# A change to a kernel

A Trainium2 kernel in raw Bass. Each change is traced through the code before it is run; then its result is given, and at the end why.

## The inputs

From the reference program:

~~~python
D_MODEL = 1024
BATCH = 1
SEQ = 512
DEPTH = 1
N_HEADS = 8
QK_NOPE_DIM = 64
QK_ROPE_DIM = 32
QK_DIM = QK_NOPE_DIM + QK_ROPE_DIM
V_HEAD_DIM = 64
Q_LORA_RANK = 256
KV_LORA_RANK = 128
ROPE_THETA = 10000.0
Q_BLOCK = 128
ATTN_WIDTH = N_HEADS * V_HEAD_DIM
LRU_WIDTH = 512
LRU_BLOCKS = 4
LRU_BLOCK_DIM = LRU_WIDTH // LRU_BLOCKS
CONV_WIDTH = 4
CONV_LEFT = 2
LRU_C = 8.0
N_DIRS = 2
N_BRANCHES = 2
D_FF = -(-8 * D_MODEL // (3 * 256)) * 256
NORM_EPS = 1e-6
C_QA = Q_LORA_RANK
C_KVA = C_QA + KV_LORA_RANK
C_KR = C_KVA + QK_ROPE_DIM
C_LX = C_KR + LRU_WIDTH
C_LY = C_LX + LRU_WIDTH
D_IN = C_LY + N_BRANCHES * D_MODEL
kernel_name = 'hybrid_mla_rglru_encoder'
_drawn_inputs = setup_inputs
def setup_inputs(seed: int = 0) -> dict:
    key = jax.random.key(seed)
    ks = jax.random.split(key, 24)
    f32 = jnp.float32
    L = DEPTH
    def nrm(k, shape, fan_in):
        return jax.random.normal(k, shape, f32) * (fan_in ** -0.5)
    def gain(k, shape):
        return jnp.ones(shape, f32) + 0.01 * jax.random.normal(k, shape, f32)
    u = jax.random.uniform(ks[14], (L, N_DIRS, LRU_WIDTH), f32, 0.9, 0.999)
    a0 = u ** (1.0 / LRU_C)
    lru_lambda = jnp.log(a0) - jnp.log1p(-a0)
    return {
        'x': jax.random.normal(ks[0], (BATCH, SEQ, D_MODEL), f32),
        'norm1_g': gain(ks[1], (L, D_MODEL)),
        'w_in': nrm(ks[2], (L, D_MODEL, D_IN), D_MODEL),
        'q_a_norm_g': gain(ks[3], (L, Q_LORA_RANK)),
        'w_q_b': nrm(ks[4], (L, Q_LORA_RANK, N_HEADS * QK_DIM), Q_LORA_RANK),
        'kv_a_norm_g': gain(ks[5], (L, KV_LORA_RANK)),
        'w_kv_b': nrm(ks[6], (L, KV_LORA_RANK, N_HEADS * (QK_NOPE_DIM + V_HEAD_DIM)), KV_LORA_RANK),
        'w_o_attn': nrm(ks[7], (L, ATTN_WIDTH, D_MODEL), ATTN_WIDTH),
        'conv_w': nrm(ks[8], (L, CONV_WIDTH, LRU_WIDTH), CONV_WIDTH),
        'conv_b': 0.1 * jax.random.normal(ks[9], (L, LRU_WIDTH), f32),
        'w_rgate': nrm(ks[10], (L, N_DIRS, LRU_BLOCKS, LRU_BLOCK_DIM, LRU_BLOCK_DIM), LRU_BLOCK_DIM),
        'b_rgate': 0.1 * jax.random.normal(ks[11], (L, N_DIRS, LRU_BLOCKS, LRU_BLOCK_DIM), f32),
        'w_igate': nrm(ks[12], (L, N_DIRS, LRU_BLOCKS, LRU_BLOCK_DIM, LRU_BLOCK_DIM), LRU_BLOCK_DIM),
        'b_igate': 0.1 * jax.random.normal(ks[13], (L, N_DIRS, LRU_BLOCKS, LRU_BLOCK_DIM), f32),
        'lru_lambda': lru_lambda,
        'w_o_lru': nrm(ks[15], (L, LRU_WIDTH, D_MODEL), LRU_WIDTH),
        'w_out': nrm(ks[16], (L, D_MODEL, D_MODEL), D_MODEL),
        'norm2_g': gain(ks[17], (L, D_MODEL)),
        'w_ffn_gate': nrm(ks[18], (L, D_MODEL, D_FF), D_MODEL),
        'w_ffn_up': nrm(ks[19], (L, D_MODEL, D_FF), D_MODEL),
        'w_ffn_down': nrm(ks[20], (L, D_FF, D_MODEL), D_FF),
        'final_g': gain(ks[21], (D_MODEL,)),
    }
def setup_inputs(seed=0):
    import zlib
    import numpy as np
    out = dict(_drawn_inputs(seed))
    spreads = {}
    factors = {'norm1_g': 8.0,
     'q_a_norm_g': 30.83,
     'kv_a_norm_g': 27.721,
     'b_rgate': 7.751,
     'b_igate': 3.865,
     'norm2_g': 39.557,
     'final_g': 30.215}
    for name, (base, spread) in spreads.items():
        noise = np.random.default_rng([zlib.crc32(name.encode()), seed]).standard_normal(out[name].shape)
        drawn = base * np.exp(spread * noise) if base else spread * noise
        out[name] = __import__('jax').numpy.asarray(drawn.astype(out[name].dtype))
    for name, factor in factors.items():
        out[name] = (out[name] * factor).astype(out[name].dtype)
    return out
~~~

## The kernel

This version passes the check below. Parts that the changes do not touch are left out, as marked.

~~~python
from contextlib import ExitStack
import numpy as np
import concourse.bass as bass
from concourse import mybir
P = 128
ALU = mybir.AluOpType
ACT = mybir.ActivationFunctionType
AX_X = mybir.AxisListType.X
F32 = mybir.dt.float32
F32R = mybir.dt.float32r
D = 1024
SEQ = 512
KD = D // P
NT = SEQ // P
HEADS, NOPE, ROPE, VD = 8, 64, 32, 64
QK = NOPE + ROPE
HALF = ROPE // 2
QL, KVL = 256, 128
CA = QL + KVL + ROPE
W = 512
NB = W // P
TAPS, LEFT = 4, 2
LRU_C = 8.0
FF = 2816
FT = FF // P
EPS = 1e-6
SCALE = float(QK) ** -0.5
C_LX, C_LY, C_G = CA, CA + W, CA + 2 * W
T_X, T_A, T_G0, T_Y, T_V, T_G1 = 0, 4, 8, 10, 14, 15
T_HEAD = 16
T_R = T_HEAD + 4 * HEADS
T_OUT = T_R + 8
T_FFN = T_OUT + 8
T_DN = T_FFN + 2 * FT
PAIR_INC = 48
ROW_G1, ROW_G2, ROW_GQ, ROW_GKV, ROW_CW, ROW_CB, ROW_BR, ROW_BI, ROW_LAM = 0, 8, 16, 18, 19, 35, 39, 47, 55
N_ROWS = 63
def rope_constants():
    inv = (1.0 / (np.float32(10000.0) ** (np.arange(0, ROPE, 2, dtype=np.float32) / np.float32(ROPE)))).astype(np.float32)
    ang = np.arange(SEQ, dtype=np.float32)[:, None] * inv[None, :]
    cos, sin = np.cos(ang).astype(np.float32), np.sin(ang).astype(np.float32)
    q = np.concatenate([np.ones((NOPE, SEQ), np.float32), cos.T, cos.T, -sin.T, sin.T], axis=0)
    k = np.stack([cos, sin], axis=1).reshape(NT, P, 2, HALF).transpose(1, 0, 2, 3)
    return np.ascontiguousarray(q), np.ascontiguousarray(k)
def build(nc, x, norm1_g, w_in, q_a_norm_g, w_q_b, kv_a_norm_g, w_kv_b, w_o_attn, conv_w, conv_b,
# ... lines 46 to 61 left out
    with ExitStack() as ctx:
        def sb(name, shape, dt=F32):
            return ctx.enter_context(nc.sbuf_tensor(name, shape, dt))
        def sem(name):
            return ctx.enter_context(nc.semaphore(name))
# ... lines 67 to 77 left out
        lru_h = lru_hy[:, 0:NB, :]
        lru_y = lru_hy[:, NB:2 * NB, :]
# ... lines 80 to 90 left out
        lru_m = sb("lru_m", [P, SEQ])
# ... lines 92 to 101 left out
        ps = ctx.enter_context(nc.psum_tensor("ps", [P, 8, SEQ], F32))
        FQA, FKVA, FK, FQ, FPT, FV = 0, 2, 3, 4, 5, 7
        FXC, FREC, FO, FACT = 4, 0, 4, 0
# ... lines 105 to 108 left out
        o_t = store[:, 16:20, :]
        q_f, q_s = store[:, 20, :], store[:, 21, :]
        lru_r = [xt[:, 0:2, :].rearrange("p t (a n) -> p (t a) n", a=2), store[:, 8:12, :]]
        lru_i = [xt[:, 2:4, :].rearrange("p t (a n) -> p (t a) n", a=2), store[:, 12:16, :]]
        lru_a, lru_t = fin_g[:, 0:SEQ], fin_g[:, SEQ:2 * SEQ]
# ... lines 114 to 132 left out
        g_done, sig_ready, exp3_ready, m2_ready, mult_ready, scan_done = (
            sem("g_done"), sem("sig_ready"), sem("exp3_ready"), sem("m2_ready"), sem("mult_ready"), sem("scan_done"))
        ixc_ready, u_ready, turned, hsum_ready = sem("ixc_ready"), sem("u_ready"), sem("turned"), sem("hsum_ready")
        y_ready, rec_full, rec_half, rec_ready = (
            sem("y_ready"), sem("rec_full"), sem("rec_half"), sem("rec_ready"))
# ... lines 138 to 145 left out
        t_done, pt_half, pt_ready, pv_done = sem("t_done"), sem("pt_half"), sem("pt_ready"), sem("pv_done")
# ... lines 147 to 184 left out
        def q_views(w, slot):
            src = raw[:, 0, 0:2 * QK].rearrange("p (k n) -> p k n", k=2)
            dst = w[:, slot, 0:2 * P].rearrange("p (k n) -> p k n", k=2)
            halves = src[:, :, NOPE:QK].rearrange("p k (b n) -> p k b n", b=2)
            return [(dst[:, :, 0:QK], src),
                    (dst[:, :, QK:QK + HALF], halves[:, :, 1, :]),
                    (dst[:, :, QK + HALF:P], halves[:, :, 0, :])]
# ... lines 192 to 207 left out
        def tiles_in(t):
            return 2 if t == T_G0 else 1
        def split_hi(act, t0, dt=0):
            kind = kind_of(t0)
            if t0 % 2 == 0:
                act.wait_ge(raw_in[t0 // 2 % 2], dt * (PAIR_INC // 4) + PAIR_INC * (t0 // 4 + 1))
            if t0 >= 4:
                act.wait_ge(w_used, dt + t0 - 3)
            if kind == "q":
                for dst, src in q_views(w_hi, t0 % 4):
                    last = nc.scalar.activation(dst, src, ACT.Copy)
            else:
                last = nc.scalar.activation(split_view(w_hi, kind, t0 % 4), raw_view(kind, t0 // 2 % 2, t0 % 2), ACT.Copy)
            last.then_inc(w_half, tiles_in(t0))
        def split_lo(dve, t0, dt=0):
            kind = kind_of(t0)
            dve.wait_ge(w_half, dt + t0 + tiles_in(t0))
            if kind == "q":
                for (dst, src), (hi, _) in zip(q_views(w_lo, t0 % 4), q_views(w_hi, t0 % 4)):
                    last = nc.vector.tensor_tensor(dst, src, hi.bitcast(F32), ALU.subtract)
            else:
                last = nc.vector.tensor_tensor(split_view(w_lo, kind, t0 % 4), raw_view(kind, t0 // 2 % 2, t0 % 2),
                                               split_view(w_hi, kind, t0 % 4).bitcast(F32), ALU.subtract)
            last.then_inc(w_ready, tiles_in(t0))
        def tile_used(eng, t):
            eng.wait_ge(w_used, t + 1)
        def a_done_wait(eng, t):
            if t < NT - 1:
                eng.wait_ge(a_done, t + 1)
            else:
                tile_used(eng, T_A + 3)
        def gates_done(eng, d, part, n):
            if part and n == NB - 1:
                eng.wait_ge(w_used, (T_G1 if d else T_G0 + 1) + 1)
            else:
                eng.wait_ge(g_done, (2 * NB - 1) * d + NB * part + n + 1)
        def gate_bank(d, part, n):
            return (4 if d != part else 0) + n
        def v_done_wait(eng, t):
            if t < NT - 1:
                eng.wait_ge(v_done, t + 1)
            else:
                tile_used(eng, T_V)
        def branch_done(eng, first, branch, m):
            if m % 2 == 0:
                eng.wait_ge(first, m // 2 + 1)
            else:
                tile_used(eng, T_R + 4 * (m // 4) + 2 * branch + m % 4 // 2)
        def w_out_done(eng, c, t):
            if t < NT - 1:
                eng.wait_ge(wo_done, (NT - 1) * c + t + 1)
            else:
                tile_used(eng, T_OUT + 4 * c + 3)
        def product(dst, l_hi, l_lo, r_hi, r_lo, start, stop):
            nc.tensor.matmul(dst, l_lo, r_hi, start=start, stop=False)
            nc.tensor.matmul(dst, l_hi, r_lo, start=False, stop=False)
            return nc.tensor.matmul(dst, l_hi, r_hi, start=False, stop=stop)
        @block.sync
        def _(sync):
            def load(p0, dp, dst, src, inc=PAIR_INC):
                if p0 >= 2:
                    sync.wait_ge(w_ready, dp * 2 + 2 * p0 - 2)
                sync.dma_start(dst, src).then_inc(raw_in[p0 % 2], inc)
            def slot(p0):
                return raw[:, p0 % 2, :]
            def k_major(p0, k):
                return slot(p0).rearrange("p (k n) -> p k n", k=k)
            def load_x(t):
                sync.dma_start(xt[:, t, :], x_v[:, t, :]).then_inc(x_in[t], 16)
            def load_lru_x(p):
                load(p, 0, k_major(p, KD), w_in_v[:, :, C_LX + 256 * p:C_LX + 256 * p + 256])
# ... lines 279 to 284 left out
            def row_load(r, src):
                sync.dma_start(rows[r:r + src.shape[0], :], src).then_inc(prm_in, 16)
# ... lines 287 to 299 left out
            def load_lru_gates(p, d, col, inc):
                for part, src in ((0, w_r_v), (1, w_i_v)):
                    load(p, 0, slot(p)[:, col + 512 * part:col + 512 * part + 512].rearrange("p (n d) -> p n d", n=NB),
                         src[:, d, :, :], inc=inc if part else 16)
# ... lines 304 to 306 left out
            load_lru_gates(7, 1, 1024, 16)
            load(7, 0, slot(7)[:, 0:512].rearrange("p (h c) -> p h c", h=HEADS), w_val_v[:, :, 1, :], inc=16)
            p_head = T_HEAD // 2
            with sync.Fori(0, HEADS) as h:
                load(p_head, h * 2, slot(p_head)[:, 0:2 * QK].rearrange("p (k n) -> p k n", k=2),
                     w_qb_v[:, :, bass.ds(h * QK, QK)], inc=32)
                sync.dma_start(slot(p_head)[:, 1024:1024 + P], w_kvb_v[:, bass.ds(h * (NOPE + VD), NOPE + VD)]).then_inc(
                    raw_in[p_head % 2], 16)
                load(p_head + 1, h * 2, k_major(p_head + 1, KD), w_in_v[:, :, bass.ds(h * 256 + C_G, 256)])
            for n, src in enumerate((w_ol_v, w_oa_v, w_ol_v, w_oa_v)):
                load(T_R // 2 + n, 0, k_major(T_R // 2 + n, 4), src[:, :, 512 * (n // 2):512 * (n // 2) + 512])
            sync.wait_ge(rec_full, NB)
            sync.dma_start(xt[:, :, :], x_v).then_inc(x_back, 16)
            sync.dma_start(fin_g[:, :], final_g.rearrange("(a n) -> a n", a=1).to_broadcast([P, D])).then_inc(fin_in, 16)
# ... lines 321 to 323 left out
            p_ffn = T_FFN // 2
            with sync.Fori(0, FT // 2) as i:
                load(p_ffn, i * 2, k_major(p_ffn, KD), w_fg_v[:, :, bass.ds(i * 256, 256)])
                load(p_ffn + 1, i * 2, k_major(p_ffn + 1, KD), w_fu_v[:, :, bass.ds(i * 256, 256)])
            p_dn = T_DN // 2
            with sync.Fori(0, FT // 4) as i:
                for j in range(2):
                    load(p_dn + j, i * 2, k_major(p_dn + j, 2), w_fd_v[:, bass.ds(i * 4 + 2 * j, 2), :])
# ... lines 332 to 337 left out
            sync.wait_ge(stored, 16 * 2 * NT)
        @block.gpsimd
        def _(pool):
            nc.gpsimd.memset(ident[:, :], 0.0).then_inc(s_ident, 1)
            pool.wait_ge(s_ident, 1)
            nc.gpsimd.affine_select(out=ident[:, :], in_=ident[:, :], compare_op=ALU.not_equal, fill=1.0,
                                    base=0, pattern=[[-1, P]], channel_multiplier=1).then_inc(s_ident, 1)
            nc.gpsimd.memset(xp[:, :, 0:LEFT], 0.0)
            nc.gpsimd.memset(xp[:, :, LEFT + SEQ:], 0.0).then_inc(s_pad, 1)
            vs = f_hi[:, FV, :].rearrange("p (t c) -> p t c", t=NT)
            def head_values(h):
                nc.gpsimd.tensor_copy(vs[:, :, 0:VD], val[:, :, bass.ds(h * VD, VD)]).then_inc(vs_half, 1)
            def gated_input(d, n):
                x_n = xc[:, n, ::-1] if d else xc[:, n, :]
                nc.gpsimd.tensor_tensor(lru_i[d][:, n, :], lru_i[d][:, n, :], x_n, ALU.mult).then_inc(ixc_ready, 1)
            def decayed_input(h, d, n, count):
                pool.wait_ge(ixc_ready, count)
                pool.wait_ge(mult_ready, h + 1)
                nc.gpsimd.tensor_tensor(lru_i[d][:, n, :], lru_i[d][:, n, :], lru_m[:, :], ALU.mult).then_inc(u_ready, 1)
            pool.wait_ge(sig_ready, 2 * NB)
            for n in range(NB):
                gated_input(0, n)
            pool.wait_ge(v_ready, NT)
            pool.wait_ge(sig_ready, 4 * NB)
            head_values(0)
            gated_input(1, 0)
            decayed_input(0, 1, 0, NB + 1)
            for h in range(1, NB):
                pool.wait_ge(pv_done, h * NT)
                head_values(h)
                gated_input(1, h)
                decayed_input(h, 1, h, h + NB + 1)
            for n in range(NB):
                pool.wait_ge(scan_done, n + 2)
                nc.gpsimd.tensor_copy(lru_h[:, n, :], lru_r[1][:, n, ::-1]).then_inc(turned, 1)
            with pool.Fori(0, NB - 1) as n:
                pool.wait_ge(pv_done, n * NT + NB * NT)
                head_values(n + NB)
                decayed_input(n + NB, 0, n, 2 * NB)
                pool.wait_ge(scan_done, n + NB + 2)
                nc.gpsimd.tensor_tensor(lru_r[0][:, n, :], lru_r[0][:, n, :], lru_h[:, n, :], ALU.add).then_inc(hsum_ready, 1)
                pool.wait_ge(hsum_ready, n + 1)
                nc.gpsimd.tensor_tensor(lru_h[:, n, :], lru_r[0][:, n, :], lru_y[:, n, :], ALU.mult).then_inc(rec_full, 1)
            pool.wait_ge(pv_done, (HEADS - 1) * NT)
            head_values(HEADS - 1)
            decayed_input(HEADS - 1, 0, NB - 1, 2 * NB)
        @block.scalar
        def _(act):
            act.dma_start(rows[ROW_G1:ROW_G1 + KD, :], norm1_g[0].rearrange("(n p) -> n p", p=P)).then_inc(g1_in, 16)
            act.wait_ge(s_ident, 2)
            nc.scalar.activation(nwt[:, 7:8], ident[:, 0:1], ACT.Sqrt)
            sums = [0]
            def square_sum(src, r, t, junk, scale=1.0):
                if sums[0] > 1:
                    act.wait_ge(ssq_ready, sums[0] - 1)
                sums[0] += 1
                nc.scalar.activation(junk, src, ACT.Square, scale=scale, accum_out=ssq[:, r, t:t + 1]).then_inc(ssq_ready, 1)
            def root(r, t, n, count):
                act.wait_ge(rms_ready, count)
                nc.scalar.activation(rstd[:, r, t:t + n], rms[:, r, t:t + n], ACT.Sqrt).then_inc(rstd_ready, 1)
            def norm_hi(row, base, half, n0, count):
                tok = slice(256 * half, 256 * half + 256)
                for b in range(KD // 2):
                    act.wait_ge(xT_done, n0 + 4 * half + b + 1)
                    for j in range(2):
                        d = 2 * b + j
                        nc.scalar.activation(hT_hi[:, d, tok], ps[:, base + b, 256 * j:256 * j + 256], ACT.Copy,
                                             scale=prm[:, row + d:row + d + 1]).then_inc(count, 1)
            for half in range(2):
# ... lines 407 to 411 left out
                split_hi(act, 2 * half + 1)
                if not half:
                    act.wait_ge(prm_ready, 1)
                norm_hi(ROW_G1, 4, half, 0, h_half)
# ... lines 416 to 429 left out
            def gate_sigmoids(d, part, blocks=range(NB)):
                for n in blocks:
                    gates_done(act, d, part, n)
                    b = gate_bank(d, part, n)
                    col = (ROW_BI if part else ROW_BR) + NB * d + n
                    src = ps[:, b, ::-1] if d else ps[:, b, :]
                    nc.scalar.activation((lru_i if part else lru_r)[d][:, n, :], src, ACT.Sigmoid,
                                         bias=prm[:, col:col + 1]).then_inc(sig_ready, 1)
            gate_sigmoids(0, 0)
# ... lines 439 to 454 left out
            for m in range(NB):
                tile_used(act, T_Y + m)
                nc.scalar.activation(lru_y[:, m, :], ps[:, m, :], ACT.Gelu_apprx_tanh).then_inc(y_ready, 1)
                if m < 2:
                    split_hi(act, T_HEAD + m)
# ... lines 460 to 462 left out
            gate_sigmoids(1, 1, (2, 3))
            def decay_block(d, n):
                col, r = n + NB * d, lru_r[d][:, n, :]
                nc.scalar.activation(lru_a, r, ACT.Exp, scale=decay[:, 1, bass.ds(col, 1)])
                nc.scalar.activation(lru_t, r, ACT.Tanh, scale=decay[:, 0, bass.ds(col, 1)])
                nc.scalar.activation(r, r, ACT.Exp, scale=decay[:, 2, bass.ds(col, 1)]).then_inc(exp3_ready, 1)
            def k_hi(h):
                tile_used(act, h * 4 + T_HEAD + 1)
                nc.scalar.activation(f_hi[0:NOPE, FK, :], ps[0:NOPE, 1, :], ACT.Copy).then_inc(k_half, 1)
            def q_hi(h):
                act.wait_ge(q_full, h + 1)
                nc.scalar.activation(f_hi[0:QK, FQ, :], q_f[0:QK, :], ACT.Copy).then_inc(q_half, 1)
            def rec_hi(n):
                act.wait_ge(rec_full, n + 1)
                nc.scalar.activation(f_hi[:, FREC + n, :], lru_h[:, n, :], ACT.Copy).then_inc(rec_half, 1)
            def o_hi(n):
                nc.scalar.activation(f_hi[:, FO + n, :], o_t[:, n, :], ACT.Copy).then_inc(ot_half, 1)
            def head(h, h0, d, last=False):
                t0, dt = T_HEAD + 4 * h0 + 4, (h - h0) * 4
                for t in range(NT):
                    act.wait_ge(nb_ready, h * 2 + t // 2 + 1)
                    nc.scalar.activation(prob[:, t, :], ps[:, 4 + t, :], ACT.Exp, bias=nbias[:, t:t + 1], scale=SCALE,
                                         accum_out=psum_p[:, t:t + 1]).then_inc(e_ready, 1)
                act.wait_ge(scan_done, h + 1)
                decay_block(d, h - NB * (1 - d))
                tile_used(act, h * 4 + T_HEAD + 2)
                if not d:
                    act.wait_ge(turned, NB)
                nc.scalar.activation(store[:, h * 2, :], ps[:, 2, :], ACT.Tanh, scale=0.5).then_inc(gl_ready, 1)
                split_hi(act, t0, dt)
                if not last:
                    split_hi(act, t0 + 1, dt)
                for kt in range(NT):
                    act.wait_ge(t_done, h * 4 + kt + 1)
                    if kt >= 2:
                        act.wait_ge(pv_done, h * 4 + kt - 1)
                    nc.scalar.activation(f_hi[:, FPT + kt % 2, :], ps[:, 4 + kt, :], ACT.Copy).then_inc(pt_half, 1)
                    if kt == 1:
                        if not last:
                            split_hi(act, t0 + 2, dt)
                        act.wait_ge(m2_ready, h + 1)
                        nc.scalar.activation(lru_m[:, :], lru_m[:, :], ACT.Sqrt).then_inc(mult_ready, 1)
                    if last and kt == 1:
                        rec_hi(0)
                        rec_hi(1)
                    if last and kt == 3:
                        rec_hi(2)
                if not last:
                    k_hi(h + 1)
                else:
                    split_hi(act, t0 + 1)
                act.wait_ge(pv_done, h * 4 + 4)
                nc.scalar.activation(o_half[0:VD, :], ps[VD:P, 4, :], ACT.Copy).then_inc(oc_ready, 1)
                if not last:
                    q_hi(h + 1)
                    split_hi(act, t0 + 3, dt)
                tile_used(act, h * 4 + T_HEAD + 3)
                nc.scalar.activation(store[:, h * 2 + 1, :], ps[:, 3, :], ACT.Tanh, scale=0.5).then_inc(gl_ready, 1)
            act.wait_ge(decay_ready, 3)
            act.wait_ge(sig_ready, 16)
            k_hi(0)
            q_hi(0)
            split_hi(act, T_HEAD + 3)
            with act.Fori(0, NB) as h:
                head(h, 0, 1)
            with act.Fori(NB, HEADS - 1) as h:
                head(h, 0, 0)
            head(HEADS - 1, HEADS - 1, 0, last=True)
            rec_hi(NB - 1)
            split_hi(act, T_R + 2)
            for n in range(NB - 1):
                o_hi(n)
            split_hi(act, T_R + 3)
            act.wait_ge(o_ready, HEADS + 1)
            o_hi(NB - 1)
            for n in range(4):
# ... lines 539 to 546 left out
            def norm_square(t):
                act.wait_ge(x2_ready, NT + t + 1)
                square_sum(xt[:, t, :], 2, t, sq_junk[:, t % 2, :])
# ... lines 550 to 563 left out
            def act_hi(n0, dn=0):
                act.wait_ge(act_ready, dn + n0 + 3)
                nc.scalar.activation(f_hi[:, FACT + n0 % 4, :], store[:, dn + n0, :], ACT.Copy).then_inc(act_half, 1)
            def ffn(i, i0):
                for j in range(2):
                    tile_used(act, i * 4 + T_FFN + j)
                    act.wait_ge(act_ready, i * 2 + j + 1)
                    nc.scalar.activation(silu[:, j, :], ps[:, 4 + j, :], ACT.Silu).then_inc(silu_ready, 1)
                    split_hi(act, T_FFN + 4 * i0 + 4 + j, (i - i0) * 4)
                    if i0:
                        act_hi(j)
                for j in range(2, 4):
                    split_hi(act, T_FFN + 4 * i0 + 4 + j, (i - i0) * 4)
                    if i0:
                        act_hi(j)
            with act.Fori(0, FT // 2 - 1) as i:
                ffn(i, 0)
            ffn(FT // 2 - 1, FT // 2 - 1)
            with act.Fori(0, 4) as i:
                for j in range(4):
                    split_hi(act, T_DN + 4 + j, i * 4)
# ... lines 585 to 588 left out
            def last_square(t, c):
                act.wait_ge(y2_ready, 2 * t + c + 1)
                square_sum(xt[:, t, 512 * c:512 * c + 512], 3, 2 * t + c, sq_junk[:, c, 0:512], scale=float(D) ** -0.5)
            def last_scale(t):
                act.wait_ge(scale_ready, t + 1)
                act.wait_ge(yg_ready, 2 * t + 1)
                nc.scalar.activation(xt[:, t, 0:512], yg[:, 2 * t, :], ACT.Copy, scale=rstd[:, 3, t:t + 1]).then_inc(fin_left, 1)
# ... lines 596 to 601 left out
        def _(dve):
            steps = [0]
            def link(ins):
                steps[0] += 1
                ins.then_inc(dve_step, 1)
                dve.wait_ge(dve_step, steps[0])
            def mean(r, t, n, width, ssq_count):
                dve.wait_ge(ssq_ready, ssq_count)
                link(nc.vector.tensor_scalar(mse[:, r, t:t + n], ssq[:, r, t:t + n], 1.0 / width, EPS, ALU.mult, ALU.add))
            def inverse(r, t, n):
                nc.vector.reciprocal(rms[:, r, t:t + n], mse[:, r, t:t + n]).then_inc(rms_ready, 1)
            def refine(r, t, n, rstd_count, done=None):
# ... lines 614 to 617 left out
                else:
                    link(nc.vector.tensor_tensor(z, y, y, ALU.mult))
                    link(nc.vector.tensor_tensor(z, z, m, ALU.mult))
                link(nc.vector.tensor_scalar(z, z, -0.5, 1.5, ALU.mult, ALU.add))
                ins = nc.vector.tensor_tensor(y, y, z, ALU.mult)
                if done is None:
# ... lines 624 to 626 left out
            def norm_begin(r, t, ssq_count):
                mean(r, t, 1, D, ssq_count)
                inverse(r, t, 1)
            def norm_end(r, t, dst, rstd_count):
                refine(r, t, 1, rstd_count)
                nc.vector.tensor_scalar(dst, xt[:, t, :], rstd[:, r, t:t + 1], None, ALU.mult).then_inc(xn_ready, 1)
            def norm_lo(row, base, half, count, done):
                tok = slice(256 * half, 256 * half + 256)
                for b in range(KD // 2):
                    dve.wait_ge(count, KD * half + 2 * b + 2)
                    for j in range(2):
                        d = 2 * b + j
                        nc.vector.scalar_tensor_tensor(
                            hT_lo[:, d, tok], ps[:, base + b, 256 * j:256 * j + 256], prm[:, row + d:row + d + 1],
                            hT_hi[:, d, tok].bitcast(F32), ALU.mult, ALU.subtract).then_inc(done, 1)
# ... lines 642 to 657 left out
            for n in range(NB):
                dve.wait_ge(xp_ready, n + 1)
                tap = [prm[:, ROW_CW + NB * j + n:ROW_CW + NB * j + n + 1] for j in range(TAPS)]
                link(nc.vector.tensor_scalar(xc[:, n, :], xp[:, n, 0:SEQ], tap[0], prm[:, ROW_CB + n:ROW_CB + n + 1],
                                             ALU.mult, ALU.add))
                for j in range(1, TAPS):
                    ins = nc.vector.scalar_tensor_tensor(xc[:, n, :], xp[:, n, j:j + SEQ], tap[j], xc[:, n, :],
                                                         ALU.mult, ALU.add)
                    if j < TAPS - 1:
                        link(ins)
# ... lines 668 to 682 left out
            e, s, s2, q, r = (sp[:, k, :] for k in (1, 2, 3, 4, 5))
            link(nc.vector.tensor_scalar(r, e, 2.0, None, ALU.add))
            link(nc.vector.reciprocal(r, r))
            link(nc.vector.tensor_tensor(s, e, r, ALU.mult))
            link(nc.vector.tensor_tensor(s2, s, s, ALU.mult))
            link(nc.vector.tensor_scalar(q, s2, 1.0 / 17, None, ALU.mult))
            for k in (15, 13, 11, 9, 7, 5, 3):
                link(nc.vector.scalar_tensor_tensor(q, q, 1.0 / k, s2, ALU.add, ALU.mult))
            link(nc.vector.scalar_tensor_tensor(q, q, 1.0, s, ALU.add, ALU.mult))
            link(nc.vector.tensor_scalar(r, lam, -1.0, 0.0, ALU.mult, ALU.max))
            link(nc.vector.scalar_tensor_tensor(q, q, 2.0, r, ALU.mult, ALU.add))
            for k, f in enumerate((LRU_C, -LRU_C, -2 * LRU_C)):
                nc.vector.tensor_scalar(decay[:, k, :], q, f, None, ALU.mult).then_inc(decay_ready, 1)
# ... lines 696 to 705 left out
            nc.vector.tensor_tensor(k1, ksc[:, 0, :, :], ksc[:, 1, :, :], ALU.subtract)
            nc.vector.tensor_tensor(k2, ksc[:, 2, :, :], ksc[:, 3, :, :], ALU.add)
            refine(1, 0, 2 * NT, 3)
            for t in range(NT):
# ... lines 710 to 729 left out
            nc.vector.sem_inc(o_ready, 1)
            nc.vector.sem_inc(scan_done, 1)
            split_lo(dve, T_HEAD + 2)
            vs = f_hi[:, FV, :].rearrange("p (t c) -> p t c", t=NT)
            def qk_lo(h):
                tile_used(dve, h * 4 + T_HEAD)
                nc.vector.tensor_tensor(q_s[NOPE:QK, :], ps[QK:P, 0, :], tab_q[QK:P, :], ALU.mult)
                nc.vector.tensor_tensor(q_f[0:QK, :], ps[0:QK, 0, :], tab_q[0:QK, :], ALU.mult).then_inc(q_prod, 1)
                dve.wait_ge(q_prod, h + 1)
                nc.vector.tensor_tensor(q_f[NOPE:QK, :], q_f[NOPE:QK, :], q_s[NOPE:QK, :], ALU.add).then_inc(q_full, 1)
                dve.wait_ge(k_half, h + 1)
                nc.vector.tensor_tensor(f_lo[0:NOPE, FK, :], ps[0:NOPE, 1, :], f_hi[0:NOPE, FK, :].bitcast(F32),
                                        ALU.subtract).then_inc(k_ready, 1)
                dve.wait_ge(q_half, h + 1)
                nc.vector.tensor_tensor(f_lo[0:QK, FQ, :], q_f[0:QK, :], f_hi[0:QK, FQ, :].bitcast(F32),
                                        ALU.subtract).then_inc(q_ready, 1)
            def rec_lo(n):
                dve.wait_ge(rec_half, n + 1)
                nc.vector.tensor_tensor(f_lo[:, FREC + n, :], lru_h[:, n, :], f_hi[:, FREC + n, :].bitcast(F32),
                                        ALU.subtract).then_inc(rec_ready, 1)
            def o_lo(n):
                dve.wait_ge(ot_half, n + 1)
                nc.vector.tensor_tensor(f_lo[:, FO + n, :], o_t[:, n, :], f_hi[:, FO + n, :].bitcast(F32),
                                        ALU.subtract).then_inc(ot_ready, 1)
            def head(h, h0, d, out_slice, pair, last=False):
                t0, dt = T_HEAD + 4 * h0 + 4, (h - h0) * 4
                n = h - NB * (1 - d)
                r = lru_r[d][:, n, :]
                for c in range(2):
                    dve.wait_ge(sc_done, h * 4 + 2 * c + 2)
                    nc.vector.reduce_max(mx[:, 2 * c:2 * c + 2], ps[:, 4 + 2 * c:6 + 2 * c, :], AX_X).then_inc(max_ready, 1)
                    dve.wait_ge(max_ready, h * 2 + c + 1)
                    nc.vector.tensor_scalar(nbias[:, 2 * c:2 * c + 2], mx[:, 2 * c:2 * c + 2], -SCALE, None,
                                            ALU.mult).then_inc(nb_ready, 1)
                dve.wait_ge(vs_half, h + 1)
                nc.vector.tensor_tensor(vs[:, :, VD:P], val[:, :, bass.ds(h * VD, VD)], vs[:, :, 0:VD].bitcast(F32),
                                        ALU.subtract).then_inc(vs_ready, 1)
                for t in range(NT):
                    dve.wait_ge(e_ready, h * 4 + t + 1)
                    nc.vector.reciprocal(rsum[:, t:t + 1], psum_p[:, t:t + 1]).then_inc(rs_ready, 1)
                    dve.wait_ge(rs_ready, h * 4 + t + 1)
                    nc.vector.tensor_scalar(prob[:, t, :], prob[:, t, :], rsum[:, t:t + 1], None, ALU.mult).then_inc(p_ready, 1)
                dve.wait_ge(exp3_ready, h + 1)
                nc.vector.scalar_tensor_tensor(lru_m[:, :], r, 1.0, lru_t, ALU.add, ALU.mult).then_inc(m2_ready, 1)
                split_lo(dve, t0, dt)
                if not last:
                    split_lo(dve, t0 + 1, dt)
                for kt in range(NT):
                    dve.wait_ge(pt_half, h * 4 + kt + 1)
                    nc.vector.tensor_tensor(f_lo[:, FPT + kt % 2, :], ps[:, 4 + kt, :], f_hi[:, FPT + kt % 2, :].bitcast(F32),
                                            ALU.subtract).then_inc(pt_ready, 1)
                    if kt == 1 and not last:
                        split_lo(dve, t0 + 2, dt)
                    if last and kt == 1:
                        rec_lo(0)
                        rec_lo(1)
                    if last and kt == 3:
                        rec_lo(2)
                if not last:
                    qk_lo(h + 1)
                else:
                    split_lo(dve, t0 + 1)
                if d:
                    dve.wait_ge(ixc_ready, pair + NB + 1)
                dve.wait_ge(oc_ready, h + 1)
                nc.vector.tensor_tensor(out_slice, ps[0:VD, 4, :], o_half[0:VD, :], ALU.add).then_inc(o_ready, 1)
                if not last:
                    split_lo(dve, t0 + 3, dt)
                dve.wait_ge(u_ready, h + 1)
                nc.vector.tensor_tensor_scan(r, lru_a, lru_i[d][:, n, :], 0.0, ALU.mult, ALU.add).then_inc(scan_done, 1)
            qk_lo(0)
            split_lo(dve, T_HEAD + 3)
            with dve.Fori(0, NB // 2) as i:
                for j in range(2):
                    head(i * 2 + j, 0, 1, o_t[VD * j:VD * j + VD, i, :], i)
            for h in range(NB, HEADS):
                head(h, h, 0, o_t[VD * (h % 2):VD * (h % 2) + VD, h // 2, :], h // 2,
                     last=h == HEADS - 1)
            dve.wait_ge(scan_done, 2 * NB + 1)
            dve.wait_ge(turned, NB)
            link(nc.vector.tensor_tensor(lru_h[:, NB - 1, :], lru_h[:, NB - 1, :], lru_r[0][:, NB - 1, :], ALU.add))
            nc.vector.tensor_tensor(lru_h[:, NB - 1, :], lru_h[:, NB - 1, :], lru_y[:, NB - 1, :], ALU.mult).then_inc(rec_full, 1)
            rec_lo(NB - 1)
            split_lo(dve, T_R + 2)
            for n in range(NB - 1):
                o_lo(n)
            split_lo(dve, T_R + 3)
            o_lo(NB - 1)
            dve.wait_ge(gl_ready, 2 * HEADS + 2)
            for half in range(2):
                for m in range(4 * half, 4 * half + 4):
                    branch_done(dve, rl_done, 0, m)
                    nc.vector.scalar_tensor_tensor(store[:, KD + m, :], store[:, KD + m, :], 1.0, ps[:, m % 4, :],
                                                   ALU.add, ALU.mult).then_inc(rl_gated, 1)
                    if m % 2 == 0:
                        split_lo(dve, T_R + 4 * half + 4 + m % 4 // 2) if not half else split_lo(dve, T_OUT + m % 4 // 2)
                for m in range(4 * half, 4 * half + 4):
                    branch_done(dve, ra_done, 1, m)
                    nc.vector.scalar_tensor_tensor(store[:, m, :], store[:, m, :], 1.0, ps[:, 4 + m % 4, :],
                                                   ALU.add, ALU.mult).then_inc(ra_gated, 1)
                    dve.wait_ge(ra_gated, m + 1)
                    dve.wait_ge(rl_gated, m + 1)
                    nc.vector.tensor_tensor(store[:, m, :], store[:, m, :], store[:, KD + m, :], ALU.add).then_inc(mg_full, 1)
                    dve.wait_ge(mg_half, m + 1)
                    nc.vector.scalar_tensor_tensor(hT_lo[:, m, :], store[:, m, :], 0.5, hT_hi[:, m, :].bitcast(F32),
                                                   ALU.mult, ALU.subtract).then_inc(mg_ready, 1)
                    if m % 2 == 0:
                        split_lo(dve, T_R + 4 * half + 6 + m % 4 // 2) if not half else split_lo(dve, T_OUT + 2 + m % 4 // 2)
            for t in range(4):
                split_lo(dve, T_OUT + 4 + t)
            dve.wait_ge(x_back, 16)
            def residual_1(t, c):
                w_out_done(dve, c, t)
                part = xt[:, t, 512 * c:512 * c + 512]
                nc.vector.tensor_tensor(part, part, ps[:, 4 * c + t, :], ALU.add).then_inc(x2_ready, 1)
            for t in range(NT):
                residual_1(t, 0)
# ... lines 847 to 863 left out
            def act_lo(n0, dn=0):
                dve.wait_ge(act_half, dn + n0 + 1)
                nc.vector.tensor_tensor(f_lo[:, FACT + n0 % 4, :], store[:, dn + n0, :],
                                        f_hi[:, FACT + n0 % 4, :].bitcast(F32), ALU.subtract).then_inc(act_split, 1)
            def ffn(i, i0):
# ... lines 869 to 872 left out
                for j in range(2):
# ... lines 874 to 878 left out
                    if i0:
                        act_lo(2 + j)
            with dve.Fori(0, FT // 2 - 1) as i:
                ffn(i, 0)
            ffn(FT // 2 - 1, FT // 2 - 1)
            with dve.Fori(0, 4) as i:
                for j in range(4):
                    split_lo(dve, T_DN + 4 + j, i * 4)
# ... lines 887 to 890 left out
            def residual(t, c):
                dve.wait_ge(dn_done, 2 * t + c + 1)
                part = xt[:, t, 512 * c:512 * c + 512]
                nc.vector.tensor_tensor(part, part, ps[:, 2 * t + c, :], ALU.add).then_inc(y2_ready, 1)
            def gained(t, c):
                col = slice(512 * c, 512 * c + 512)
                dve.wait_ge(y2_ready, 2 * t + c + 1)
                nc.vector.tensor_tensor(yg[:, 2 * t + c, :], xt[:, t, col], fin_g[:, col], ALU.mult).then_inc(yg_ready, 1)
            def last_root(t):
                dve.wait_ge(ssq_ready, 4 * NT + 2 * t + 2)
                link(nc.vector.scalar_tensor_tensor(mse[:, 3, t:t + 1], ssq[:, 3, 2 * t:2 * t + 1], EPS,
                                                    ssq[:, 3, 2 * t + 1:2 * t + 2], ALU.add, ALU.add))
                inverse(3, t, 1)
            def last_scale(t):
                refine(3, t, 1, NT + 4 + t, done=scale_ready)
                dve.wait_ge(scale_ready, t + 1)
                dve.wait_ge(yg_ready, 2 * t + 2)
                nc.vector.tensor_scalar(xt[:, t, 512:D], yg[:, 2 * t + 1, :], rstd[:, 3, t:t + 1], None,
                                        ALU.mult).then_inc(fin_right, 1)
# ... lines 910 to 917 left out
        def _(pe):
            def cols_tile(t0, dt, bank, ks=range(KD)):
                wh = split_view(w_hi, "cols", t0 % 4)
                wl = split_view(w_lo, "cols", t0 % 4)
                if 0 in ks:
                    pe.wait_ge(w_ready, dt + t0 + 1)
                for k in ks:
                    last = product(ps[:, bank, :], wh[:, k, :], wl[:, k, :], hT_hi[:, k, :], hT_lo[:, k, :],
                                   k == 0, k == KD - 1)
                return last
            def used(ins, n=1):
                ins.then_inc(w_used, n)
# ... lines 930 to 932 left out
            def transpose_half(src, count, half, base):
                for j in range(2):
                    t = 2 * half + j
                    pe.wait_ge(xn_ready, count + t + 1)
                    for d in range(KD):
                        col = 256 * (d % 2) + P * j
                        ins = nc.tensor.transpose(ps[:, base + d // 2, col:col + P], src[:, t, P * d:P * d + P], ident[:, :])
                        if j and d % 2:
                            ins.then_inc(xT_done, 1)
            def half_tile(t0, bank, half, h_sem=None):
                tok = slice(256 * half, 256 * half + 256)
                wh, wl = split_view(w_hi, "cols", t0 % 4), split_view(w_lo, "cols", t0 % 4)
                pe.wait_ge(w_ready, t0 + 1)
                for k in range(KD):
                    if h_sem is not None:
                        pe.wait_ge(h_sem, KD * half + k + 1)
                    last = product(ps[:, bank, tok], wh[:, k, :], wl[:, k, :], hT_hi[:, k, tok], hT_lo[:, k, tok],
                                   k == 0, k == KD - 1)
                return last
# ... lines 952 to 1024 left out
            def q_and_k(h):
                dt = h * 4
                pe.wait_ge(w_ready, dt + T_HEAD + 1)
                for k in range(2):
                    col = slice(P * k, P * k + P)
                    last = product(ps[:, 0, :], w_hi[:, 0, col], w_lo[:, 0, col], f_hi[:, FQA + k, :], f_lo[:, FQA + k, :],
                                   k == 0, k == 1)
                used(last)
                pe.wait_ge(w_ready, dt + T_HEAD + 2)
                used(product(ps[:, 1, :], w_hi[:, 1, 0:P], w_lo[:, 1, 0:P], f_hi[:, FKVA, :], f_lo[:, FKVA, :], True, True))
            def weighted_values(h, kt):
                pe.wait_ge(pt_ready, h * 4 + kt + 1)
                def both():
                    return nc.tensor.matmul(ps[:, 4, :], vs[:, kt, :], f_hi[:, FPT + kt % 2, :], start=kt == 0, stop=kt == NT - 1)
                def small():
                    return nc.tensor.matmul(ps[0:VD, 4, :], vs[:, kt, 0:VD], f_lo[:, FPT + kt % 2, :], start=False, stop=False)
                if kt == 0:
                    both()
                    small().then_inc(pv_done, 1)
                else:
                    small()
                    both().then_inc(pv_done, 1)
            def wo_product(half, branch, j, c, ks):
                t0, m = T_R + 4 * half + 2 * branch + j, 4 * half + 2 * j + c
# ... lines 1049 to 1059 left out
                if 3 in ks:
                    if c == 0:
                        last.then_inc(ra_done if branch else rl_done, 1)
                    else:
                        used(last)
            def head(h, more):
                dt = h * 4
                pe.wait_ge(gl_ready, h * 2 + 1)
                cols_tile(T_HEAD + 2, dt, 2, range(0, 5))
                pe.wait_ge(q_ready, h + 1)
                pe.wait_ge(k_ready, h + 1)
                pe.wait_ge(o_ready, h + 1)
                for t in range(NT):
                    tok = slice(P * t, P * t + P)
                    product(ps[:, 4 + t, :], f_hi[0:QK, FQ, tok], f_lo[0:QK, FQ, tok], f_hi[0:QK, FK, :], f_lo[0:QK, FK, :],
                            True, True).then_inc(sc_done, 1)
                used(cols_tile(T_HEAD + 2, dt, 2, range(5, KD)))
                pe.wait_ge(gl_ready, h * 2 + 2)
                cols_tile(T_HEAD + 3, dt, 3, range(0, 5))
                pe.wait_ge(p_ready, h * 4 + 4)
                for kt in range(NT):
                    for t in range(NT):
                        ins = nc.tensor.transpose(ps[:, 4 + kt, P * t:P * t + P], prob[:, t, P * kt:P * kt + P], ident[:, :])
                    ins.then_inc(t_done, 1)
                cols_tile(T_HEAD + 3, dt, 3, (5,))
                pe.wait_ge(vs_ready, h + 1)
                weighted_values(h, 0)
                used(cols_tile(T_HEAD + 3, dt, 3, (6, 7)))
                weighted_values(h, 1)
                if more:
                    q_and_k(h + 1)
                else:
                    wo_product(0, 0, 0, 0, range(0, 2))
                weighted_values(h, 2)
                weighted_values(h, 3)
# ... lines 1095 to 1101 left out
            wo_product(0, 0, 0, 1, range(0, 3))
            pe.wait_ge(gl_ready, 2 * HEADS + 2)
            for c in range(2):
                wo_product(0, 0, 1, c, range(0, 3))
            for j in range(2):
                for c in range(2):
                    wo_product(0, 0, j, c, (3,))
            pe.wait_ge(o_ready, HEADS + 1)
            for j in range(2):
                for c in range(2):
# ... lines 1112 to 1116 left out
            def w_out_product(n, kk, t):
                k, c, slot, wcol = 2 * (n % 4) + kk, n // 4, (T_OUT + n) % 4, slice(512 * kk, 512 * kk + 512)
                tok = slice(P * t, P * t + P)
                return product(ps[:, 4 * c + t, :], hT_hi[:, k, tok], hT_lo[:, k, tok],
                               w_hi[:, slot, wcol], w_lo[:, slot, wcol], k == 0, k == KD - 1)
# ... lines 1122 to 1153 left out
            def down(n0, dn, toks):
                pe.wait_ge(w_ready, dn + T_DN + n0 + 1)
                pe.wait_ge(act_split, dn + n0 + 1)
                for t in toks:
                    for c in range(2):
                        last = down_part(n0, t, c, False)
                return last
            def down_part(n0, t, c, stop):
                a, s, tok = FACT + n0 % 4, n0 % 4, slice(P * t, P * t + P)
                return product(ps[:, 2 * t + c, :], f_hi[:, a, tok], f_lo[:, a, tok], w_hi[:, s, 512 * c:512 * c + 512],
                               w_lo[:, s, 512 * c:512 * c + 512], n0 == 0, stop)
# ... lines 1165 to 1175 left out
            def down_ends(t, c, ns):
                for n in ns:
                    pe.wait_ge(w_ready, T_DN + n + 1)
                    pe.wait_ge(act_split, n + 1)
                    last = down_part(n, t, c, n == FT - 1)
                if n == FT - 1:
                    last.then_inc(dn_done, 1)
# ... lines 1183 to 1189 left out
_INS = ["x", "norm1_g", "w_in", "q_a_norm_g", "w_q_b", "kv_a_norm_g", "w_kv_b", "w_o_attn", "conv_w", "conv_b",
        "w_rgate", "b_rgate", "w_igate", "b_igate", "lru_lambda", "w_o_lru", "w_out", "norm2_g", "w_ffn_gate",
        "w_ffn_up", "w_ffn_down", "final_g"]
def kernel(**inputs):
# ... lines 1194 to 1198 left out
    for name, a in [(n, inputs[n]) for n in _INS] + [("rope_q", tab_q), ("rope_k", tab_k)]:
        a = np.ascontiguousarray(a)
        arrays[f"in_{name}_dram"] = a
        args.append(nc.dram_tensor(f"in_{name}_dram", a.shape, mybir.dt.from_np(a.dtype), kind="ExternalInput").ap())
    args.append(nc.dram_tensor("out_dram", (1, SEQ, D), F32, kind="ExternalOutput").ap())
# ... lines 1204 to 1207 left out
~~~

## The check

Each version is built for the chip and then run in the instruction-level simulator with its race detector on. The run must end, and the outputs must be finite and agree with the reference within bounds. A version can fail by a data race, a semaphore race, a deadlock, NaN or inf, wrong values, a read of memory that it has not written, or a refusal by the build. The simulator fills memory that was never written with NaN and refuses most reads of bytes that still belong to an earlier tile.

## Change 1, to the kernel above

~~~diff
--- before.py
+++ after.py
@@ -483,8 +483,14 @@
                     act.wait_ge(nb_ready, h * 2 + t // 2 + 1)
                     nc.scalar.activation(prob[:, t, :], ps[:, 4 + t, :], ACT.Exp, bias=nbias[:, t:t + 1], scale=SCALE,
                                          accum_out=psum_p[:, t:t + 1]).then_inc(e_ready, 1)
-                act.wait_ge(scan_done, h + 1)
-                decay_block(d, h - NB * (1 - d))
+                def decays():
+                    act.wait_ge(scan_done, h + 1)
+                    decay_block(d, h - NB * (1 - d))
+                def multiplier():
+                    act.wait_ge(m2_ready, h + 1)
+                    nc.scalar.activation(lru_m[:, :], lru_m[:, :], ACT.Sqrt).then_inc(mult_ready, 1)
+                if last:
+                    decays()
                 tile_used(act, h * 4 + T_HEAD + 2)
                 if not d:
                     act.wait_ge(turned, NB)
@@ -500,8 +506,9 @@
                     if kt == 1:
                         if not last:
                             split_hi(act, t0 + 2, dt)
-                        act.wait_ge(m2_ready, h + 1)
-                        nc.scalar.activation(lru_m[:, :], lru_m[:, :], ACT.Sqrt).then_inc(mult_ready, 1)
+                            decays()
+                        else:
+                            multiplier()
                     if last and kt == 1:
                         rec_hi(0)
                         rec_hi(1)
@@ -518,6 +525,8 @@
                     split_hi(act, t0 + 3, dt)
                 tile_used(act, h * 4 + T_HEAD + 3)
                 nc.scalar.activation(store[:, h * 2 + 1, :], ps[:, 3, :], ACT.Tanh, scale=0.5).then_inc(gl_ready, 1)
+                if not last:
+                    multiplier()
             act.wait_ge(decay_ready, 3)
             act.wait_ge(sig_ready, 16)
             k_hi(0)
@@ -751,6 +760,12 @@
                 dve.wait_ge(ot_half, n + 1)
                 nc.vector.tensor_tensor(f_lo[:, FO + n, :], o_t[:, n, :], f_hi[:, FO + n, :].bitcast(F32),
                                         ALU.subtract).then_inc(ot_ready, 1)
+            def scan(h):
+                d = int(h < NB)
+                n = h - NB * (1 - d)
+                dve.wait_ge(u_ready, h + 1)
+                nc.vector.tensor_tensor_scan(lru_r[d][:, n, :], lru_a, lru_i[d][:, n, :], 0.0, ALU.mult,
+                                             ALU.add).then_inc(scan_done, 1)
             def head(h, h0, d, out_slice, pair, last=False):
                 t0, dt = T_HEAD + 4 * h0 + 4, (h - h0) * 4
                 n = h - NB * (1 - d)
@@ -769,8 +784,13 @@
                     nc.vector.reciprocal(rsum[:, t:t + 1], psum_p[:, t:t + 1]).then_inc(rs_ready, 1)
                     dve.wait_ge(rs_ready, h * 4 + t + 1)
                     nc.vector.tensor_scalar(prob[:, t, :], prob[:, t, :], rsum[:, t:t + 1], None, ALU.mult).then_inc(p_ready, 1)
-                dve.wait_ge(exp3_ready, h + 1)
-                nc.vector.scalar_tensor_tensor(lru_m[:, :], r, 1.0, lru_t, ALU.add, ALU.mult).then_inc(m2_ready, 1)
+                def squared_multiplier():
+                    dve.wait_ge(exp3_ready, h + 1)
+                    nc.vector.scalar_tensor_tensor(lru_m[:, :], r, 1.0, lru_t, ALU.add, ALU.mult).then_inc(m2_ready, 1)
+                if h:
+                    scan(h - 1)
+                if last:
+                    squared_multiplier()
                 split_lo(dve, t0, dt)
                 if not last:
                     split_lo(dve, t0 + 1, dt)
@@ -795,15 +815,14 @@
                 nc.vector.tensor_tensor(out_slice, ps[0:VD, 4, :], o_half[0:VD, :], ALU.add).then_inc(o_ready, 1)
                 if not last:
                     split_lo(dve, t0 + 3, dt)
-                dve.wait_ge(u_ready, h + 1)
-                nc.vector.tensor_tensor_scan(r, lru_a, lru_i[d][:, n, :], 0.0, ALU.mult, ALU.add).then_inc(scan_done, 1)
+                if not last:
+                    squared_multiplier()
+                else:
+                    scan(h)
             qk_lo(0)
             split_lo(dve, T_HEAD + 3)
-            with dve.Fori(0, NB // 2) as i:
-                for j in range(2):
-                    head(i * 2 + j, 0, 1, o_t[VD * j:VD * j + VD, i, :], i)
-            for h in range(NB, HEADS):
-                head(h, h, 0, o_t[VD * (h % 2):VD * (h % 2) + VD, h // 2, :], h // 2,
+            for h in range(HEADS):
+                head(h, h, int(h < NB), o_t[VD * (h % 2):VD * (h % 2) + VD, h // 2, :], h // 2,
                      last=h == HEADS - 1)
             dve.wait_ge(scan_done, 2 * NB + 1)
             dve.wait_ge(turned, NB)
~~~

### Trace

1. The hunks, in the diff's order.
 - ACT `head`: `decays()` (wait `scan_done`, then three activations on `lru_a`, `lru_t` and `lru_r`) stays before the gate Tanh only for the last head.
 - ACT, `kt == 1`: non-last heads run `decays()` there. The last head keeps `multiplier()` (wait `m2_ready`, Sqrt on `lru_m`, increment `mult_ready`).
 - ACT, end of `head`: non-last heads run `multiplier()` after the second Tanh.
 - DVE: new `scan(h)`, waiting `u_ready >= h + 1`, reading `lru_a` and `lru_i`, writing `lru_r`, incrementing `scan_done`.
 - DVE `head`: `scan(h - 1)` comes after the four `prob` scalings. `squared_multiplier()` stays there only for the last head.
 - DVE, end of `head`: `squared_multiplier()` for non-last heads, `scan(h)` for the last.
 - DVE: the head loop is fully unrolled, with `h0 = h`, `d = int(h < NB)` and pair `h // 2`.
 - GpSimd, PE and sync get no change.

2. Do the unrolled arguments match the old ones? Old head 3 had i=1, j=1: `t0 = 20`, `dt = 12`, output `o_t[64:128, 1, :]`, pair 1. New head 3 has `t0 = 32`, `dt = 0`, the same output slice, pair 1. The wait total `dt + t0 + 1` is 33 both ways, and slot `t0 % 4` is 0 both ways. `kind_of` is left out, so its answer at 24, 28 and 32 is not traced. The old heads 4 to 7 already called it with unrolled indices.

3. Is the new `scan` legal for its operands? `lru_r[d][:, n, :]`, `lru_a` and `lru_i[d][:, n, :]` are the operands of the old scan, with `n = h` for h below 4 and `n = h - 4` above. Head 3 gives d=1, n=3; head 4 gives d=0, n=0. Across the border, `scan(3)` called inside head 4 computes its own d and n, so it addresses `lru_r[1][:, 3, :]`, the right block.

4. Head 0 by hand. `scan_done` is 1 from `nc.vector.sem_inc(scan_done, 1)`. ACT reaches `kt == 1`, waits `scan_done >= 1`, passes, and raises `exp3_ready` to 1. DVE finishes its four tiles, runs `split_lo(dve, t0 + 3, dt)`, then waits `exp3_ready >= 1` and raises `m2_ready` to 1. ACT has issued `split_hi(act, t0 + 3, dt)` before its second Tanh, so DVE's split is fed. ACT then meets `m2_ready >= 1` and raises `mult_ready` to 1. GpSimd's `decayed_input(0, 1, 0, NB + 1)` meets `mult_ready >= 1` and raises `u_ready` to 1. No cycle in this head.

5. Head 1. GpSimd continues with `pool.wait_ge(pv_done, 4)` and `head_values(1)`, so `vs_half` becomes 2. DVE passes `vs_half >= 2`, scales `prob`, then `scan(0)` meets `u_ready >= 1` and makes `scan_done` 2. ACT at `kt == 1` waits `scan_done >= 2`: met. The scan sits before `split_lo(dve, t0, dt)`, and ACT's wait sits after `pt_half` for kt=1, so neither blocks the other.

6. Can the shared `lru_a`, `lru_t` and `lru_m` be overwritten too early in heads 0 to 3? ACT's write of `lru_a` in head 1 follows `scan_done >= 2`, the last reader's completion. The read of `lru_t` by head 0's multiplier led to `m2_ready`, `mult_ready`, `u_ready` and then that scan, so it is finished too. DVE's next write of `lru_m` waits `exp3_ready >= 2`, which follows `scan_done`, which follows GpSimd's `u_ready`. Sqrt in place follows `m2_ready`. These uses are ordered by semaphore waits, so they do not rest on queue order. The multiplier also has its `r` input ready through `exp3_ready`.

7. Heads 2 and 3 repeat this. At the end of head 3: `exp3_ready` 4, `m2_ready` 4, `mult_ready` 4, `u_ready` 4, `scan_done` 4 (the initial one plus scans 0, 1 and 2). Formerly scan 3 ran at the end of head 3, making it 5. `vs_half` is 4, from `head_values(0)` and the loop `for h in range(1, NB)`.

8. Does GpSimd, which was not altered, still get its count between heads 3 and 4? After the loop it runs `for n in range(NB): pool.wait_ge(scan_done, n + 2)` followed by the reversed copy into `lru_h`. Trips n=0, 1, 2 need 2, 3, 4 and pass, so `turned` reaches 3. Trip n=3 needs `scan_done >= 5`, that is, scan 3.

9. Where is scan 3? In DVE head 4, under `if h: scan(h - 1)`. The instructions before it in that head include `dve.wait_ge(vs_half, h + 1)`, here `vs_half >= 5`. The fifth increment comes from `head_values(n + NB)` with n=0, in `with pool.Fori(0, NB - 1) as n:`, which GpSimd reaches only after trip n=3 of step 8. DVE waits for GpSimd's `vs_half`, and GpSimd waits for DVE's `scan_done`. Each queue is in program order, so neither can pass its wait.

10. Could another increment break the cycle? The final `dve.wait_ge(scan_done, 2 * NB + 1)` is 9, equal to one initial increment plus eight scans, and the old chain used the same numbers. `vs_half` is raised once per `head_values`, and its consumer waits `h + 1` per head. An extra increment would make those waits wrong, so the counts leave no spare one. The cycle holds for any timing.

11. ACT in head 4 also stops: it finishes the four Exp and reaches `act.wait_ge(turned, NB)`, needing 4 while `turned` is 3. PE stops at `vs_ready` at the latest. The wait for `turned` protects `store[:, 8, :]`, which is the start of `lru_r[1]`.

12. The same pattern recurs later. GpSimd trip n=0 waits `scan_done >= n + NB + 2` = 6, meaning scan 4, before trip n=1 supplies `vs_half` 6. Scan 4 in head 5 lies behind that value. Heads 6 and 7 have it too, though execution never arrives there.

13. Weighing. Heads 0 to 3 show no race, no unwritten read and no operand fault, and the values up to there are ordered. The fault met first is certain on every schedule: DVE blocked on `vs_half >= 5`, GpSimd on `scan_done >= 5`. The forecast is that the run stalls in head 4.

Verdict before the run: it deadlocks (chance of passing: 2 in 100).

### Result

The version deadlocked.

~~~text
DeadlockException: Deadlock detected!
simulate(): machine quiescent with 53 timeline(s) still parked — deadlock:
  core 0 I-1598: parked on SemWait { wait: SyncWait { sync_type: semaphore, id: 160, ant_name: Some("vs_half"), wait_mode: sem_ge_imm, wait_value: Some(5), wait_reg: None }, receive_overhead_ns: 7 }
  core 0 I-258: parked on SemWait { wait: SyncWait { sync_type: semaphore, id: 143, ant_name: Some("scan_done"), wait_mode: sem_ge_imm, wait_value: Some(5), wait_reg: None }, receive_overhead_ns: 35 }
[cut]
~~~

## Trying a fix

Steps 8, 9 and 12 already found this fault: I-1598 is the DVE's `vs_half` wait for 5 in head 4, I-258 GpSimd's `scan_done` wait for 5. The repair must run every deferred scan before its head's `vs_half` wait, which also covers heads 5 to 7; the rest of the message is cut.

~~~diff
--- before.py
+++ after.py
@@ -777,4 +777,6 @@
                     nc.vector.tensor_scalar(nbias[:, 2 * c:2 * c + 2], mx[:, 2 * c:2 * c + 2], -SCALE, None,
                                             ALU.mult).then_inc(nb_ready, 1)
+                if h:
+                    scan(h - 1)
                 dve.wait_ge(vs_half, h + 1)
                 nc.vector.tensor_tensor(vs[:, :, VD:P], val[:, :, bass.ds(h * VD, VD)], vs[:, :, 0:VD].bitcast(F32),
@@ -788,6 +790,4 @@
                     dve.wait_ge(exp3_ready, h + 1)
                     nc.vector.scalar_tensor_tensor(lru_m[:, :], r, 1.0, lru_t, ALU.add, ALU.mult).then_inc(m2_ready, 1)
-                if h:
-                    scan(h - 1)
                 if last:
                     squared_multiplier()
~~~

`scan(h - 1)` now needs only `u_ready` at h, fed by the previous head's `multiplier()` and by GpSimd work that precedes the next `head_values`. Scan 3 frees `turned`; scans 4, 5 and 6 free the trips of the Fori. `lru_a`, `lru_t` and `lru_m` keep the same semaphore chain, and no count changes. The remaining risk is a fault in heads 4 to 7 that the stall hid, or in the left-out `kind_of`; both look small. Chance of passing: 90 in 100.

The patched version passed the check.

The run confirms that the cycle is gone in heads 4 to 7; the patched version was not run on a chip. No wait is lost and the deferral past the head boundary stays. Given up is the scan's place behind the four `prob` scalings, which now queue behind its `u_ready` wait. "The repair must run every deferred scan" before that wait is too strong: GpSimd's `head_values(h)` could instead come before its wait for scan `h - 1`.

## Why change 1 failed

A wait can be met only by an increment whose own path does not pass through that wait. The rule comes from the code, each queue taking its waits in program order. In the passing kernel the scan closed each head, so it stood before the next head's wait for `head_values` and GpSimd could go on. A chip would hang too (not run): the Trainium skill's page on debugging hangs names an unsatisfiable set of semaphore waits as a cause.

The trace in hindsight. The forecast before the first run was right, and steps 8 and 9 decided it. Step 11's "PE stops at `vs_ready` at the latest" holds as a bound, and the exact place is earlier: PE meets `pe.wait_ge(p_ready, h * 4 + 4)`, here 20, first, and DVE, held at `vs_half`, has scaled no `prob` tile of head 4, so `p_ready` is 16. Step 2 left `kind_of` at 24, 28 and 32 open; the patched version keeps that unrolled DVE loop and passed, which settles it.

To carry over. When a change delays a producer on one engine, list the waits it now stands behind, and check that the engine satisfying each of them does not first wait, directly or through another engine, for that same producer, above all where that engine switches from one loop to the next.
